# A change to a kernel

A Trainium2 kernel in Tile. Each change is traced through the code before it is run; then its result is given, and at the end why.

## The inputs

From the reference program:

~~~python
D_MODEL = 2048
BATCH = 1
SEQ = 256
DEPTH = 1
CHUNK = 64
CONV_WIDTH = 1024
CONV_K = 3
HG_HEADS = 8
HG_DK = 128
HG_DV = 128
HG_WIDTH = HG_HEADS * HG_DK
HG_CHUNK = 16
ATT_HEADS = 8
ATT_DH = 128
ATT_WIDTH = ATT_HEADS * ATT_DH
ATT_LEFT_CHUNKS = 8
BAND = ATT_LEFT_CHUNKS + 1
MAX_REL_DIST = 256
D_FF = 4 * D_MODEL
PLE_DIM = 256
N_BRANCH = 3
EPS = 1e-6
LB_FLOOR = 1e-30
MASK_VALUE = -1e30
IN_COLS = 3 * CONV_WIDTH + 4 * HG_WIDTH + 3 * ATT_WIDTH + N_BRANCH * D_MODEL
kernel_name = "hybrid_gated_conv_hgrn2_chunkattn_encoder"
_drawn_inputs = setup_inputs
def setup_inputs(seed: int = 0) -> dict:
    key = jax.random.key(seed)
    ks = jax.random.split(key, 20)
    f32 = jnp.float32
    def nrm(k, shape, scale):
        return jax.random.normal(k, shape, f32) * scale
    return {
        "x": nrm(ks[0], (BATCH, SEQ, D_MODEL), 1.0),
        "p": nrm(ks[1], (DEPTH, BATCH, SEQ, PLE_DIM), 1.0),
        "w_in": nrm(ks[2], (DEPTH, D_MODEL, IN_COLS), D_MODEL ** -0.5),
        "conv_w": nrm(ks[3], (DEPTH, CONV_K, CONV_WIDTH), CONV_K ** -0.5),
        "hg_lb_logits": nrm(ks[4], (DEPTH, HG_WIDTH), 0.5),
        "hg_norm_g": 1.0 + nrm(ks[5], (DEPTH, HG_DV), 0.02),
        "att_rel_bias": nrm(ks[6], (DEPTH, ATT_HEADS, 2 * MAX_REL_DIST + 1), 0.2),
        "w_branch": nrm(ks[7], (DEPTH, N_BRANCH, CONV_WIDTH, D_MODEL), CONV_WIDTH ** -0.5),
        "w_o": nrm(ks[8], (DEPTH, D_MODEL, D_MODEL), D_MODEL ** -0.5),
        "w_ff1": nrm(ks[9], (DEPTH, D_MODEL, D_FF), D_MODEL ** -0.5),
        "w_ff2": nrm(ks[10], (DEPTH, D_FF, D_MODEL), D_FF ** -0.5),
        "w_ple_in": nrm(ks[11], (DEPTH, PLE_DIM, D_MODEL), PLE_DIM ** -0.5),
        "w_ple_gate": nrm(ks[12], (DEPTH, D_MODEL, D_MODEL), D_MODEL ** -0.5),
        "g_mix": 1.0 + nrm(ks[13], (DEPTH, D_MODEL), 0.02),
        "g_ff": 1.0 + nrm(ks[14], (DEPTH, D_MODEL), 0.02),
        "g_ple": 1.0 + nrm(ks[15], (DEPTH, D_MODEL), 0.02),
        "g_final": 1.0 + nrm(ks[16], (D_MODEL,), 0.02),
    }
def setup_inputs(seed=0):
    import zlib
    import numpy as np
    out = dict(_drawn_inputs(seed))
    spreads = {}
    factors = {'hg_norm_g': 8.0, 'att_rel_bias': 4.234, 'g_ff': 3.489, 'g_ple': 8.0, 'g_final': 2.904}
    for name, (base, spread) in spreads.items():
        noise = np.random.default_rng([zlib.crc32(name.encode()), seed]).standard_normal(out[name].shape)
        drawn = base * np.exp(spread * noise) if base else spread * noise
        out[name] = __import__('jax').numpy.asarray(drawn.astype(out[name].dtype))
    for name, factor in factors.items():
        out[name] = (out[name] * factor).astype(out[name].dtype)
    return out
~~~

## The kernel

This version passes the check below. Parts that the changes do not touch are left out, as marked.

~~~python
from contextlib import ExitStack
import concourse.bass as bass
import concourse.tile as tile
from concourse import mybir
from concourse._compat import with_exitstack
F32 = mybir.dt.float32
F32R = mybir.dt.float32r
U32 = mybir.dt.uint32
AF = mybir.ActivationFunctionType
ALU = mybir.AluOpType
AX = mybir.AxisListType
P = 128
T = 256
D = 2048
NK = D // P
CW = 1024
DFF = 8192
PLE = 256
EPS = 1e-6
LB_FLOOR = 1e-30
MASK = -1e30
MAX_REL = 256
GH = 4
NFG = 4
FT = DFF // P // NFG
PLE_AT = 1
WARM = 8
NORM_AT = 5
NC = D // 512
TURN_AT = 2
HALF = D // 2
GATES = ((1, "hg"), (2, "at"), (0, "cv"))
SEVEN = (1, 2, 4, 6)
C_CB, C_CC, C_CH, C_HQ, C_HF, C_HI, C_HG, C_AQ, C_AK, C_AV = [1024 * i for i in range(10)]
C_GA, C_GB, C_GC = 10240, 12288, 14336
def units():
    def tile_a(name, row, col, n):
        return [("a", name, row + 1024 * j, col) for j in range(n)]
    def pair_a(name, row, c0, c1):
        return [("a", name, row, c0), ("a", name, row, c1),
                ("a", name, row + 1024, c0), ("a", name, row + 1024, c1)]
    def tile_b(name, col, row=0, n=8):
        return [("b", name, row + 256 * j, col) for j in range(n)]
    def half_b(name, col, row=0, n=8, seven=()):
        for g in range(n):
            r = row + 256 * g
            if g in seven:
                yield "c", name, (r, col), (r, col + 512)
                yield "c", name, (r + P, col + 512), (r + P, col)
            else:
                yield "b", name, r, col
                yield "b", name, r, col + 512
    out = []
    for g in range(2):
        out += tile_b("w_in", C_HI + 512 * g)
        for h in range(4 * g, 4 * g + 4):
            for c in (C_HQ, C_HF, C_HG):
                out += tile_a("w_in", 0, c + P * h, 2)
        for h in range(4 * g, 4 * g + 4):
            for c in (C_AQ, C_AK):
                out += tile_a("w_in", 0, c + P * h, 2)
        out += tile_b("w_in", C_AV + 512 * g)
    for h in range(2):
        out += half_b("w_branch", HALF * h, GATES[0][0] * CW, 4)
    for j, _ in GATES:
        for h in range(2):
            out += half_b("w_in", (C_GA, C_GB, C_GC)[j] + HALF * h, seven=SEVEN)
            if j == GATES[0][0]:
                for i in range(4 * h, 4 * h + 4):
                    for c in (C_CC, C_CH, C_CB):
                        out += tile_a("w_in", 0, c + P * i, 2)
            else:
                out += half_b("w_branch", HALF * h, j * CW, 4)
    for c in range(NC):
        out += tile_b("w_o", 512 * c)
    for f in range(NFG):
        out += pair_a("w_ff1", 0, f * 2048, f * 2048 + P)
        for i in range(2, FT):
            out += tile_a("w_ff1", 0, f * 2048 + P * i, 2)
        for c in range(NC):
            out += tile_b("w_ff2", 512 * c, f * 2048)
            if f == PLE_AT:
                out += tile_b("w_ple_in", 512 * c, 0, 1)
    for c in range(NC):
        out += tile_b("w_ple_gate", 512 * c)
    return out
@with_exitstack
def encoder_kernel(ctx: ExitStack, tc: tile.TileContext, xT, xtok, pT, wst, gains, gfin, convw, lblog,
                   normg, relb, out):
    nc = tc.nc
    V, S, G, PE = nc.vector, nc.scalar, nc.gpsimd, nc.tensor
    cst = ctx.enter_context(tc.tile_pool(name="cst", bufs=1))
    wp = ctx.enter_context(tc.tile_pool(name="wp", bufs=5))
    big = ctx.enter_context(tc.tile_pool(name="big", bufs=1))
    ev = ctx.enter_context(tc.tile_pool(name="ev", bufs=8))
    PS = bass.MemoryType.PSUM
    acc = tc.alloc_tile_pool(name="acc", bufs=4, space=PS, reuse_waits="tile")
    bgp = tc.alloc_tile_pool(name="bgp", bufs=2, space=PS, reuse_waits="tile")
    class Banks:
        def __init__(self, pool, name):
            self.pool, self.name = pool, name
        def tile(self, shape, dtype, name):
            return self.pool.tile(shape, dtype, name=self.name, tag="bank")
    def tt(out_, a, b, op):
        V.tensor_tensor(out_, a, b, op=op)
    gn = cst.tile([P, 3, NK], F32, name="gn")
    zeros = cst.tile([P, P], F32, name="zeros")
    V.memset(zeros, 0.0)
    wz = bgp.tile([P, 512], F32, name="bg")
    for _ in range(WARM):
        PE.matmul(wz[:, 0:P], zeros, zeros, start=True, stop=True)
    warm = cst.tile([P, 2], F32, name="warm")
    V.memset(warm, 1.0)
    S.activation(warm[:, 0:1], warm[:, 1:2], AF.Copy)
    g_mix, g_ff, g_ple = (gn[:, j, :] for j in range(3))
    xr = big.tile([P, NK, T], F32, name="xr", tag="b16", bufs=2)
    class Stream:
        def __init__(self):
            self.n = 0
            self.raw = None
        def whole(self):
            assert self.n % 2 == 0 and self.n >= 8
            raw = wp.tile([P, 2, 1024], F32, name="raw", bufs=3)
            nc.sync.dma_start(raw, wst[self.n // 2].rearrange("p (a b) -> p a b", a=2))
            self.n += 2
            return raw.rearrange("p a b -> p (a b)")
        def unit(self, hi=None, lo=None, adds=False):
            r, half = divmod(self.n, 2)
            if half == 0:
                self.raw = wp.tile([P, 2, 1024], F32, name="raw", bufs=3)
# ... lines 131 to 146 left out
            if hi is None:
                hi = wp.tile([P, 1024], F32R, name="hi")
            if lo is None:
                lo = wp.tile([P, 1024], F32R, name="lo")
# ... lines 151 to 165 left out
    XN = big.tile([P, NK, 512], F32R, name="XN", tag="b32")
    def load_x(k, n):
        nc.sync.dma_start(xr[:, k:k + n, :], xT[:, k:k + n, :])
    def split(dst, src, gain=None):
        if gain is None:
            S.activation(dst[:, 0:T], src, AF.Copy)
            tt(dst[:, T:2 * T], src, dst[:, 0:T].bitcast(F32), ALU.subtract)
        else:
            S.activation(dst[:, 0:T], src, AF.Copy, scale=gain)
            V.scalar_tensor_tensor(dst[:, T:2 * T], src, gain, dst[:, 0:T].bitcast(F32),
                                   op0=ALU.mult, op1=ALU.subtract)
    def wide(name="wide"):
        return ev.tile([P, 512], F32, name=name, tag="w2")
    def narrow(name):
        return wide(name)[:, 0:T]
    stream = Stream()
    nxt = stream.unit
    def mm_a(ps, unit, x, k0, nk=8, first=False, last=False, w0=0):
        hi, lo = unit
        for j in range(nk):
            w = slice(w0 + P * j, w0 + P * j + P)
            k = k0 + j
            PE.matmul(ps, hi[:, w], x[:, k, :], start=first and j == 0, stop=False,
                      skip_group_check=True)
            PE.matmul(ps[:, 0:T], lo[:, w], x[:, k, 0:T], start=False, stop=last and j == nk - 1,
                      skip_group_check=True)
    def joined(ps):
        t = narrow("t")
        S.activation(t, ps[:, T:2 * T], AF.Copy)
        s = narrow("s")
        tt(s, ps[:, 0:T], t, ALU.add)
        return s
    def prod_a(x, n=2):
        ps = acc.tile([P, 512], F32, name="ps")
        for j in range(n):
            mm_a(ps, nxt(), x, 8 * j, first=j == 0, last=j == n - 1)
            if j < n - 1:
                step()
        return joined(ps)
    def prods(x, n):
        p0 = acc.tile([P, 512], F32, name="ps")
        p1 = acc.tile([P, 512], F32, name="ps")
        for j in range(2):
            mm_a(p0, nxt(), x, 8 * j, first=j == 0, last=j == 1)
            mm_a(p1, nxt(), x, 8 * j, first=j == 0, last=j == 1)
            while side:
                step()
        yield 0, joined(p0)
        yield 1, joined(p1)
        for i in range(2, n):
            yield i, prod_a(x)
    side = []
    def step():
        for it in side[:]:
            if next(it, StopIteration) is StopIteration:
                side.remove(it)
    def mm_b(ps, unit, x, k0, t, first=False, last=False):
        hi, lo = unit
        for j in range(2):
            k = k0 + j
            w = slice(512 * j, 512 * j + 512)
            xh, xl = block(x, k, t)
            PE.matmul(ps, xh, hi[:, w], start=first and j == 0, stop=False)
            PE.matmul(ps, xh, lo[:, w], start=False, stop=False)
            PE.matmul(ps, xl, hi[:, w], start=False, stop=last and j == 1)
    def prod_t(x, n=8):
        ps = [acc.tile([P, 512], F32, name="ps") for _ in range(2)]
        for u in range(n):
            unit = nxt()
            for t in range(2):
                mm_b(ps[t], unit, x, 2 * u, t, first=u == 0, last=u == n - 1)
            step()
        return ps
    def mm3(ps, x, w, first=False, last=False):
        PE.matmul(ps, x[0], w[0], start=first, stop=False)
        PE.matmul(ps, x[0], w[1], start=False, stop=False)
        PE.matmul(ps, x[1], w[0], start=False, stop=last)
    def block(x, k, t):
        if isinstance(x, list):
            x, k = x[k // 8], k % 8
        return x[:, k, P * t:P * t + P], x[:, k, T + P * t:T + P * t + P]
    def split_w(w, n):
        hi = wp.tile([P, 1024], F32R, name="hi")
        lo = wp.tile([P, 1024], F32R, name="lo")
        S.activation(hi[:, 0:n], w, AF.Copy)
        tt(lo[:, 0:n], w, hi[:, 0:n].bitcast(F32), ALU.subtract)
        return [(hi[:, a:a + 512], lo[:, a:a + 512]) for a in range(0, n, 512)]
    def seven(c, y, x, k, xs, first, last):
        raw = stream.whole()
        b11, = split_w(raw[:, 0:512], 512)
        mm3(y[0], block(x, k, 0), b11, first, last)
        t13 = p2.tile([P, 1024], F32, name="tw", bufs=2)
        tt(t13, raw[:, 512:1536], raw[:, 0:1024], ALU.subtract)
        b22, b21 = split_w(raw[:, 1024:2048], 1024)
        mm3(c[1], (xs[:, 3, :], xs[:, 7, :]), b22)
        mm3(c[0], block(x, k + 1, 0), b21)
        t24 = p2.tile([P, 1024], F32, name="tw", bufs=2)
        tt(t24[:, 0:512], raw[:, 1024:1536], t13[:, 0:512], ALU.subtract)
        tt(t24[:, 512:1024], raw[:, 1536:2048], t24[:, 0:512], ALU.subtract)
        t1, t3 = split_w(t13, 1024)
        mm3(y[1], (xs[:, 0, :], xs[:, 4, :]), t1, first, last)
        mm3(y[3], (xs[:, 2, :], xs[:, 6, :]), t3, first, last)
        t2, t4 = split_w(t24, 1024)
        mm3(y[2], (xs[:, 1, :], xs[:, 5, :]), t2, first, last)
        mm3(c[2], block(x, k + 1, 1), t4)
    def forms(xs, a):
        f = ev.tile([P, 4, P], F32, name="f", tag="w2")
        tt(f[:, 0, :], a[:, 0, P:T], a[:, 1, P:T], ALU.add)
        tt(f[:, 1, :], f[:, 0, :], a[:, 0, 0:P], ALU.subtract)
        tt(f[:, 2, :], a[:, 0, 0:P], a[:, 0, P:T], ALU.subtract)
        tt(f[:, 3, :], a[:, 1, 0:P], f[:, 1, :], ALU.subtract)
        S.activation(xs[:, 0:4, :], f, AF.Copy)
        tt(xs[:, 4:8, :], f, xs[:, 0:4, :].bitcast(F32), ALU.subtract)
    def prod_h(x, n=8, xs=None, adds=False):
        c = [acc.tile([P, 512], F32, name="ps") for _ in range(4)]
        y = None
        for g in range(n):
            if xs is not None and g in SEVEN:
                if y is None:
                    y = [acc.tile([P, 512], F32, name="ps") for _ in range(4)]
                seven(c, y, x, 2 * g, xs[SEVEN.index(g)], g == SEVEN[0], g == SEVEN[-1])
                step()
            else:
                for h in range(2):
                    unit = nxt(adds=adds and h == 0)
                    for t in range(2):
                        mm_b(c[2 * t + h], unit, x, 2 * g, t, first=g == 0, last=g == n - 1)
                    step()
        if xs is None:
            return c
        o = [wide("o") for _ in range(4)]
        S.activation(o[0], y[0], AF.Copy)
        tt(o[1], y[2], o[0], ALU.add)
        tt(o[2], y[3], o[1], ALU.add)
        tt(o[1], y[1], o[1], ALU.add)
        tt(o[3], y[1], o[2], ALU.add)
        for i in range(4):
            tt(o[i], c[i], o[i], ALU.add)
        return o
    def prod_b(x, dst):
        ps = prod_t(x)
        def evacuate():
            yield
            yield
            for t in range(2):
                S.activation(dst[:, t, :], ps[t], AF.Copy, scale=rcol[:, t:t + 1])
        side.append(evacuate())
    def turn(src, c, put):
        for _ in range(TURN_AT):
            yield
        for q in range(2):
            pt = bgp.tile([P, 2, T], F32, name="bg")
            for b in range(2):
                for t in range(2):
                    PE.transpose(pt[:, b, P * t:P * t + P],
                                 src[t][:, P * (2 * q + b):P * (2 * q + b) + P], ident)
            put(4 * c + 2 * q, pt)
    ident = cst.tile([P, P], F32, name="ident")
    ones_d = cst.tile([P, P], F32, name="ones_d")
    mask1 = cst.tile([P, 64], F32, name="mask1")
    masks = {H: cst.tile([P, 3, 32 // H], F32, name=f"mask{H}") for H in (2, 8, 32)}
    epst = cst.tile([P, 1], F32, name="epst")
# ... lines 328 to 330 left out
    G.affine_select(out=ident, in_=ident, compare_op=ALU.is_equal, fill=0.0, base=0,
                    pattern=[[-1, P]], channel_multiplier=1)
    def block_mask(m, step, lo, n):
        count = m.shape[1]
        G.memset(m, 1.0)
        G.affine_select(out=m, in_=m, compare_op=ALU.is_ge, fill=0.0, base=-lo,
                        pattern=[[-step, count]], channel_multiplier=1)
        G.affine_select(out=m, in_=m, compare_op=ALU.is_ge, fill=0.0, base=lo + n - 1,
                        pattern=[[step, count]], channel_multiplier=-1)
    block_mask(mask1, 2, 0, 1)
    for H, m in masks.items():
        for j in range(3):
            block_mask(m[:, j, :], 4 * H, j * H, H)
    rstd = cst.tile([P, T], F32, name="rstd")
    rcol = cst.tile([P, 2], F32, name="rcol")
    def norm1():
        for _ in range(NORM_AT):
            yield
        a = p1.tile([P, 4, T], F32, name="sq4", tag="aq")
        S.activation(a, xr[:, 0:4, :], AF.Square)
        for r in range(1, 4):
            yield
            b = p1.tile([P, 4, T], F32, name="sq4", tag=("ak", "av")[r % 2])
            S.activation(b, xr[:, 4 * r:4 * r + 4, :], AF.Square)
# ... lines 355 to 360 left out
        pc = bgp.tile([P, 512], F32, name="bg")
# ... lines 362 to 364 left out
    def mean_square(ss):
        pr = bgp.tile([P, 512], F32, name="bg")
        PE.matmul(pr[:, 0:T], ones_d, ss, start=True, stop=True)
        return pr[:, 0:T]
    yhg = big.tile([P, 8, 512], F32R, name="yhg", tag="b16", bufs=2)
    yat = big.tile([P, 8, 512], F32R, name="yat", tag="b16", bufs=2)
    p1 = tc.alloc_tile_pool(name="p1", bufs=1, reuse_waits="tile")
    def scaled(dst):
        tt(dst, prod_a(XN), rstd, ALU.mult)
        step()
    cw = cst.tile([P, 3, 8], F32, name="cw")
    lbl = cst.tile([P, 8], F32, name="lbl")
    ng = cst.tile([P, 1], F32, name="ng")
    lb = cst.tile([P, 8], F32, name="lb")
    le = cst.tile([P, 8], F32, name="le")
    lr = cst.tile([P, 8], F32, name="lr")
    lbf = cst.tile([P, 8], F32, name="lbf")
    oml = cst.tile([P, 8], F32, name="oml")
    def small_inputs():
        nc.sync.dma_start(cw, convw)
        nc.sync.dma_start(lbl, lblog)
        nc.sync.dma_start(ng, normg)
        tt(lb, lbl, lbl, ALU.subtract)
        S.activation(le, lb, AF.Exp)
        V.reciprocal(lr, le)
        tt(le, le, lr, ALU.mult)
        tt(lb, le, le, ALU.subtract)
        V.tensor_scalar(lbf, lb, LB_FLOOR, None, op0=ALU.max)
        V.tensor_scalar(oml, lb, -1.0, 1.0, op0=ALU.mult, op1=ALU.add)
    def hgrn(g, W, q, f, k, sg, v):
        n8 = 2 * GH
        AT = p1.tile([P, n8, P], F32, name="AT")
        X = p1.tile([P, GH, P], F32, name="X")
# ... lines 398 to 400 left out
        def scores(t):
            pl = bgp.tile([P, GH, T], F32, name="pl", bufs=1)
            for h in range(GH):
                PE.matmul(pl[:, h, 0:192], k[:, h, P * t:P * t + P], W[:, 2 * h + t, :],
                          start=True, stop=True)
            return pl, AT[:, GH * t:GH * t + GH, :]
# ... lines 407 to 423 left out
        tot = p1.tile([P, GH * T // 2], F32, name="tot2")
        tt(tot, f2[:, :, 0], f2[:, :, 1], ALU.mult)
        for H in (2, 8, 32):
# ... lines 427 to 430 left out
            def over(a, m):
                return a.to_broadcast([P, a.shape[1], m, H])
# ... lines 433 to 436 left out
            if H < 32:
                u = p1.tile([P, n, 2], F32, name=f"u{H}")
                nt = p1.tile([P, n], F32, name=f"tot{4 * H}")
# ... lines 440 to 442 left out
            else:
                u = p1.tile([P, n, 2], F32, name=f"u{H}")
# ... lines 445 to 467 left out
        pl = bgp.tile([P, GH, P], F32, name="bg")
# ... lines 469 to 473 left out
        os = p1.tile([P, 2, GH, P], F32, name="os", tag="W")
        ms = p1.tile([P, 2, GH], F32, name="ms")
        for t in range(2):
            po = bgp.tile([P, GH, P], F32, name="bg")
# ... lines 478 to 491 left out
        for t in range(2):
            c = slice(P * t, P * t + P)
            pt = bgp.tile([P, GH, P], F32, name="bg")
# ... lines 495 to 503 left out
    def attention(h, q, k, sT):
        yield
        scale = P ** -0.5
        bias = p1.tile([P, T], F32, name="bias", bufs=2)
        nc.sync.dma_start(bias, relb[h])
        G.memset(bias[0:64, 192:256], MASK)
        ps = bgp.tile([P, 512], F32, name="bg")
        PE.matmul(ps[:, 0:P], q[:, 0:P], k[:, 0:P], start=True, stop=True)
        PE.matmul(ps[:, P:384], q[:, P:T], k, start=True, stop=True)
        s = p1.tile([P, 384], F32, name="s_at", bufs=2)
# ... lines 514 to 517 left out
        st = p1.tile([P, 8], F32, name="st", bufs=2)
# ... lines 519 to 528 left out
        pt = bgp.tile([P, 512], F32, name="bg")
# ... lines 530 to 533 left out
    for g in range(2):
        hv = p1.tile([P, 2, 512], F32, name="hv")
        hq = p1.tile([P, GH, T], F32, name="hq")
        hw = p1.tile([P, 2 * GH, 192], F32, name="W")
        hf = p1.tile([P, GH, T], F32, name="hf")
        hk = p1.tile([P, GH, T], F32, name="hk")
        hs = p1.tile([P, GH, T], F32, name="hs")
# ... lines 541 to 543 left out
        for j in range(GH):
# ... lines 545 to 547 left out
            step()
            z = narrow("z")
            scaled(z)
            S.activation(hf[:, j, :], z, AF.Sigmoid)
            V.tensor_scalar(hf[:, j, :], hf[:, j, :], oml[:, h:h + 1], lbf[:, h:h + 1],
                            op0=ALU.mult, op1=ALU.add)
            S.activation(hk[:, j, :], z, AF.Sigmoid, scale=-1.0)
            V.tensor_scalar(hk[:, j, :], hk[:, j, :], oml[:, h:h + 1], None, op0=ALU.mult)
            z = narrow("z")
            scaled(z)
            S.activation(hs[:, j, :], z, AF.Sigmoid)
            tt(hs[:, j, :], hs[:, j, :], z, ALU.mult)
        side.append(hgrn(g, hw, hq, hf, hk, hs, hv))
        av = p1.tile([P, 2, 512], F32, name="av")
        aq = p1.tile([P, GH, T], F32, name="aq")
        ak = p1.tile([P, GH, T], F32, name="ak")
        aw = p1.tile([P, GH, 384], F32, name="aw")
        for j in range(GH):
            scaled(aq[:, j, :])
            scaled(ak[:, j, :])
            side.append(attention(GH * g + j, aq[:, j, :], ak[:, j, :], aw[:, j, :]))
        prod_b(XN, av)
        while side:
            step()
        for j in range(GH):
            po = bgp.tile([P, 512], F32, name="bg")
            v0, v1 = (av[:, t, P * j:P * j + P] for t in range(2))
            PE.matmul(po[:, 0:T], v0, aw[:, j, 0:T], start=True, stop=False,
                      skip_group_check=True)
            PE.matmul(po[:, P:T], v1, aw[:, j, T:384], start=False, stop=True,
                      skip_group_check=True)
            split(yat[:, GH * g + j, :], po[:, 0:T])
    p1.release()
    bgp.release()
    acc.release()
    psum = tc.alloc_tile_pool(name="psum", bufs=8, space=PS, reuse_waits="tile")
    acc, bgp = Banks(psum, "ps"), Banks(psum, "bg")
    late = tc.alloc_tile_pool(name="late", bufs=1, reuse_waits="tile")
    p2 = tc.alloc_tile_pool(name="p2", bufs=1, reuse_waits="tile")
    XS = [p2.tile([P, 8, P], F32R, name=f"XS{i}") for i in range(len(SEVEN))]
    def rescale():
        for g in range(NK // 2):
            hi, lo = (XN[:, 2 * g:2 * g + 2, a:a + T] for a in (0, T))
            a = ev.tile([P, 2, T], F32, name="a", tag="w2")
            tt(a, hi.bitcast(F32), lo.bitcast(F32), ALU.add)
            tt(a, a, rstd[:, None, :].to_broadcast([P, 2, T]), ALU.mult)
            S.activation(hi, a, AF.Copy)
            tt(lo, a, hi.bitcast(F32), ALU.subtract)
            yield
            if g in SEVEN:
                forms(XS[SEVEN.index(g)], a)
            yield
    m = p2.tile([P, 2, D], F32, name="m")
    side.append(rescale())
    for h in range(2):
        for q, b in enumerate(prod_h(yhg, 4, adds=True)):
            c = HALF * h + 512 * (q % 2)
            S.activation(m[:, q // 2, c:c + 512], b, AF.Copy)
    while side:
        step()
    ycv = late.tile([P, 8, 512], F32R, name="ycv", tag="c16")
    def conv(i):
        u = p2.tile([P, 2 * T], F32, name="u")
        y = narrow("z")
        G.memset(u[:, 0:2], 0.0)
        cc = prod_a(XN)
        step()
        tt(u[:, 2:T + 2], prod_a(XN), cc, ALU.mult)
        step()
        V.tensor_scalar(y, u[:, 2:T + 2], cw[:, 2, i:i + 1], None, op0=ALU.mult)
        V.scalar_tensor_tensor(y, u[:, 1:T + 1], cw[:, 1, i:i + 1], y, op0=ALU.mult, op1=ALU.add)
        V.scalar_tensor_tensor(y, u[:, 0:T], cw[:, 0, i:i + 1], y, op0=ALU.mult, op1=ALU.add)
        tt(y, prod_a(XN), y, ALU.mult)
        step()
        split(ycv[:, i, :], y)
    M = [None] * 2
    def put_m(k, pt):
        k, m = k % 8, M[k // 8]
        hi = m[:, k:k + 2, 0:T]
        S.activation(hi, pt, AF.Copy)
        tt(m[:, k:k + 2, T:2 * T], pt, hi.bitcast(F32), ALU.subtract)
    for i, (_, y) in enumerate(GATES):
        for h in range(2):
            sg = prod_h(XN, xs=XS)
            for s in sg:
                S.activation(s, s, AF.Sigmoid)
            ps = prod_h({"at": yat, "cv": ycv}[y], 4) if i else None
            for t in range(2):
                for n in range(2):
                    c = HALF * h + 512 * n
                    dst, s = m[:, t, c:c + 512], sg[2 * t + n]
                    if i == 0:
                        tt(dst, dst, s, ALU.mult)
                    else:
                        tt(s, ps[2 * t + n], s, ALU.mult)
                        tt(dst, dst, s, ALU.add)
            if i == 0:
                for c in range(4 * h, 4 * h + 4):
                    conv(c)
            if i == 2:
                M[h] = big.tile([P, 8, 512], F32R, name=f"M{h}", tag="b16", bufs=2)
                for c in (2 * h, 2 * h + 1):
                    side.append(turn([m[:, t, 512 * c:512 * c + 512] for t in range(2)], c, put_m))
    while side:
        step()
    p2.release()
    hh = late.tile([P, 2, D], F32, name="hh", tag="c16")
    for t in range(2):
        nc.sync.dma_start(hh[:, t, :], xtok[:, t, :])
    XF = big.tile([P, NK, 512], F32R, name="XF", tag="b32")
    def put_split(dst, gain):
        def put(k, pt):
            for b in range(2):
                split(dst[:, k + b, :], pt[:, b, :], gain[:, k + b:k + b + 1])
        return put
    def chunk(c, t):
        return hh[:, t, 512 * c:512 * c + 512]
    def add_square(ss, c, t):
        junk = wide()
        S.activation(junk, chunk(c, t), AF.Square, accum_out=ss[:, t, c:c + 1])
    def mean_rows(dst, ss, t):
        V.tensor_reduce(dst[:, t:t + 1], ss[:, t, :], axis=AX.X, op=ALU.add)
        V.tensor_scalar(dst[:, t:t + 1], dst[:, t:t + 1], 1.0 / D, EPS, op0=ALU.mult, op1=ALU.add)
    ss = cst.tile([P, 2, NC], F32, name="ss")
    for c in range(NC):
        ps = prod_t(M)
        for t in range(2):
            tt(chunk(c, t), ps[t], chunk(c, t), ALU.add)
        side.append(turn([chunk(c, t) for t in range(2)], c, put_split(XF, g_ff)))
        for t in range(2):
            add_square(ss, c, t)
    r2 = cst.tile([P, 2], F32, name="r2")
    for t in range(2):
        mean_rows(r2, ss, t)
    V.reciprocal(r2, r2)
    pf = tc.alloc_tile_pool(name="pf", bufs=1, reuse_waits="tile")
    gf = pf.tile([P, D], F32, name="gf")
    p3 = tc.alloc_tile_pool(name="p3", bufs=1, reuse_waits="tile")
    A = [big.tile([P, FT // 2, 512], F32R, name="A0", tag="b16", bufs=2),
         p3.tile([P, FT // 2, 512], F32R, name="A1")]
    pr = p3.tile([P, 2, T], F32, name="pr")
    nc.sync.dma_start(pr, pT)
    nc.sync.dma_start(gf, gfin.to_broadcast([P, D]))
    PX = p3.tile([P, 2, 512], F32R, name="PX")
    for k in range(2):
        split(PX[:, k, :], pr[:, k, :])
    pe = big.tile([P, 2, D], F32, name="pe", tag="b16", bufs=2)
    for f in range(NFG):
        for i, s in prods(XF, FT):
            u = narrow("z")
            V.scalar_tensor_tensor(u, s, 0.0, s, op0=ALU.max, op1=ALU.mult)
            split(A[i // 8][:, i % 8, :], u)
        if f == NFG - 1:
            XG = big.tile([P, NK, 512], F32R, name="XG", tag="b32")
        for c in range(NC):
            ps = prod_t(A)
            for t in range(2):
                V.scalar_tensor_tensor(chunk(c, t), ps[t], r2[:, t:t + 1], chunk(c, t),
                                       op0=ALU.mult, op1=ALU.add)
            if f == NFG - 1:
                side.append(turn([chunk(c, t) for t in range(2)], c, put_split(XG, g_ple)))
                for t in range(2):
                    add_square(ss, c, t)
            if f == PLE_AT:
                ps = prod_t(PX, 1)
                for t in range(2):
                    S.activation(pe[:, t, 512 * c:512 * c + 512], ps[t], AF.Copy)
    r3 = cst.tile([P, 2], F32, name="r3")
    ss2 = cst.tile([P, 2, NC], F32, name="ss2")
    rf = cst.tile([P, 2], F32, name="rf")
    def inverse_rms(dst, ss, t):
        mean_rows(dst, ss, t)
        S.activation(dst[:, t:t + 1], dst[:, t:t + 1], AF.Sqrt)
        V.reciprocal(dst[:, t:t + 1], dst[:, t:t + 1])
    def gated(c, t, ps):
        sg = wide()
        S.activation(sg, ps, AF.Sigmoid, scale=r3[:, t:t + 1])
        tt(sg, sg, pe[:, t, 512 * c:512 * c + 512], ALU.mult)
        tt(chunk(c, t), chunk(c, t), sg, ALU.add)
        add_square(ss2, c, t)
    def write(t):
        c = NC - 1
        V.scalar_tensor_tensor(chunk(c, t), chunk(c, t), rf[:, t:t + 1], gf[:, 512 * c:D],
                               op0=ALU.mult, op1=ALU.mult)
        nc.sync.dma_start(out[:, t, 512 * c:D], chunk(c, t))
        for i in range(c):
            if i % 2:
                V.tensor_scalar(chunk(i, t), chunk(i, t), rf[:, t:t + 1], None, op0=ALU.mult)
            else:
                S.activation(chunk(i, t), chunk(i, t), AF.Copy, scale=rf[:, t:t + 1])
            nc.sync.dma_start(out[:, t, 512 * i:512 * i + 512], chunk(i, t))
    for t in range(2):
        inverse_rms(r3, ss, t)
    for c in range(NC - 1):
        ps = prod_t(XG)
        for t in range(2):
            gated(c, t, ps[t])
            tt(chunk(c, t), chunk(c, t), gf[:, 512 * c:512 * c + 512], ALU.mult)
    p3.release()
    p4 = tc.alloc_tile_pool(name="p4", bufs=1, reuse_waits="tile")
    his = p4.tile([P, 6, 1024], F32R, name="his")
    los = big.tile([P, 4, 1024], F32R, name="los", tag="b16", bufs=2)
    los2 = p4.tile([P, 2, 1024], F32R, name="los2")
    ps = [acc.tile([P, 512], F32, name="ps") for _ in range(2)]
    us = []
    for u in range(8):
        us.append(nxt(his[:, u, :], los[:, u, :] if u < 4 else los2[:, u - 4, :]) if u < 6 else nxt())
        mm_b(ps[0], us[u], XG, 2 * u, 0, first=u == 0, last=u == 7)
    gated(NC - 1, 0, ps[0])
    for u in range(8):
        mm_b(ps[1], us[u], XG, 2 * u, 1, first=u == 0, last=u == 7)
    inverse_rms(rf, ss2, 0)
    write(0)
    gated(NC - 1, 1, ps[1])
    inverse_rms(rf, ss2, 1)
    write(1)
    p4.release()
    pf.release()
    late.release()
    psum.release()
def kernel(**inputs):
    import numpy as np
# ... lines 770 to 772 left out
    w = {k: a[k].reshape(-1, a[k].shape[-1]) for k in
         ("w_in", "w_branch", "w_o", "w_ff1", "w_ff2", "w_ple_in", "w_ple_gate")}
    us = units()
    assert len(us) % 2 == 0
    wst = np.empty((len(us) // 2, P, 2, 1024), np.float32)
    for n, (kind, name, *at) in enumerate(us):
        m, dst = w[name], wst[n // 2, :, n % 2, :]
        if kind == "a":
            r, c = at
            dst.reshape(P, 8, P)[:] = m[r:r + 1024, c:c + P].reshape(8, P, P).transpose(1, 0, 2)
        elif kind == "c":
            for i, (r, c) in enumerate(at):
# ... lines 785 to 788 left out
    def feature_major(m, n):
        return np.ascontiguousarray(m.reshape(T, n, P).transpose(2, 1, 0))
    def token_major(m):
        return np.ascontiguousarray(m.reshape(2, P, -1).transpose(1, 0, 2))
    def per_partition(v, n):
        return v.reshape(n, P).T
# ... lines 795 to 809 left out
    args = [nc.dram_tensor(k, v.shape, F32, kind="ExternalInput").ap() for k, v in arrays.items()]
    out = nc.dram_tensor("out", (P, 2, D), F32, kind="ExternalOutput").ap()
# ... lines 812 to 817 left out
~~~

## The check

Each version is built for the chip and then run in the instruction-level simulator with its race detector on. The run must end, and the outputs must be finite and agree with the reference within bounds. A version can fail by a data race, a semaphore race, a deadlock, NaN or inf, wrong values, a read of memory that it has not written, or a refusal by the build. The simulator fills memory that was never written with NaN and refuses most reads of bytes that still belong to an earlier tile. Tile gives a tile its slot at its first write; tiles of one tag take their slots in the order in which the code first writes them, while other ready work may be reordered; a deadlock over slots is found when the kernel is built. The race detector takes semaphore waits and drains, with what follows from them, as order. Queue order serves between TensorE's matmuls and transposes, except in the row-tile case below; on another engine it does not order a compute instruction's write after an earlier compute instruction's read, whatever the distance. It also counts as data races, when nothing orders them, two engines on one PSUM bank and 32-partition quadrant, reads included; two matmuls from different row tiles of one tiling mode into one bank and quadrant; and two Pool instructions in which different Q7 cores both read or both write the same 16 partitions, the cores being counted from each operand's start partition. A wait on an engine's compute instruction covers its earlier compute instructions. Most reads of SBUF or PSUM bytes last written under another tensor's name are refused, padding included.

## Change 1, to the kernel above

~~~diff
--- before.py
+++ after.py
@@ -23,7 +23,6 @@
 GH = 4
 NFG = 4
 FT = DFF // P // NFG
-PLE_AT = 1
 WARM = 8
 NORM_AT = 5
 NC = D // 512
@@ -31,14 +30,12 @@
 HALF = D // 2
 GATES = ((1, "hg"), (2, "at"), (0, "cv"))
 SEVEN = (1, 2, 4, 6)
+SEVEN_FF = (2, 4)
 C_CB, C_CC, C_CH, C_HQ, C_HF, C_HI, C_HG, C_AQ, C_AK, C_AV = [1024 * i for i in range(10)]
 C_GA, C_GB, C_GC = 10240, 12288, 14336
 def units():
     def tile_a(name, row, col, n):
         return [("a", name, row + 1024 * j, col) for j in range(n)]
-    def pair_a(name, row, c0, c1):
-        return [("a", name, row, c0), ("a", name, row, c1),
-                ("a", name, row + 1024, c0), ("a", name, row + 1024, c1)]
     def tile_b(name, col, row=0, n=8):
         return [("b", name, row + 256 * j, col) for j in range(n)]
     def half_b(name, col, row=0, n=8, seven=()):
@@ -73,14 +70,13 @@
                 out += half_b("w_branch", HALF * h, j * CW, 4)
     for c in range(NC):
         out += tile_b("w_o", 512 * c)
+    for c in range(NC):
+        out += tile_b("w_ple_in", 512 * c, 0, 1)
     for f in range(NFG):
-        out += pair_a("w_ff1", 0, f * 2048, f * 2048 + P)
-        for i in range(2, FT):
-            out += tile_a("w_ff1", 0, f * 2048 + P * i, 2)
-        for c in range(NC):
-            out += tile_b("w_ff2", 512 * c, f * 2048)
-            if f == PLE_AT:
-                out += tile_b("w_ple_in", 512 * c, 0, 1)
+        for h in range(2):
+            out += half_b("w_ff1", f * 2048 + HALF * h, seven=SEVEN_FF)
+        for h in range(2):
+            out += half_b("w_ff2", HALF * h, f * 2048, seven=SEVEN_FF)
     for c in range(NC):
         out += tile_b("w_ple_gate", 512 * c)
     return out
@@ -92,7 +88,7 @@
     cst = ctx.enter_context(tc.tile_pool(name="cst", bufs=1))
     wp = ctx.enter_context(tc.tile_pool(name="wp", bufs=5))
     big = ctx.enter_context(tc.tile_pool(name="big", bufs=1))
-    ev = ctx.enter_context(tc.tile_pool(name="ev", bufs=8))
+    ev = ctx.enter_context(tc.tile_pool(name="ev", bufs=7))
     PS = bass.MemoryType.PSUM
     acc = tc.alloc_tile_pool(name="acc", bufs=4, space=PS, reuse_waits="tile")
     bgp = tc.alloc_tile_pool(name="bgp", bufs=2, space=PS, reuse_waits="tile")
@@ -202,18 +198,6 @@
             if j < n - 1:
                 step()
         return joined(ps)
-    def prods(x, n):
-        p0 = acc.tile([P, 512], F32, name="ps")
-        p1 = acc.tile([P, 512], F32, name="ps")
-        for j in range(2):
-            mm_a(p0, nxt(), x, 8 * j, first=j == 0, last=j == 1)
-            mm_a(p1, nxt(), x, 8 * j, first=j == 0, last=j == 1)
-            while side:
-                step()
-        yield 0, joined(p0)
-        yield 1, joined(p1)
-        for i in range(2, n):
-            yield i, prod_a(x)
     side = []
     def step():
         for it in side[:]:
@@ -254,12 +238,12 @@
         raw = stream.whole()
         b11, = split_w(raw[:, 0:512], 512)
         mm3(y[0], block(x, k, 0), b11, first, last)
-        t13 = p2.tile([P, 1024], F32, name="tw", bufs=2)
+        t13 = twp.tile([P, 1024], F32, name="tw", bufs=2)
         tt(t13, raw[:, 512:1536], raw[:, 0:1024], ALU.subtract)
         b22, b21 = split_w(raw[:, 1024:2048], 1024)
         mm3(c[1], (xs[:, 3, :], xs[:, 7, :]), b22)
         mm3(c[0], block(x, k + 1, 0), b21)
-        t24 = p2.tile([P, 1024], F32, name="tw", bufs=2)
+        t24 = twp.tile([P, 1024], F32, name="tw", bufs=2)
         tt(t24[:, 0:512], raw[:, 1024:1536], t13[:, 0:512], ALU.subtract)
         tt(t24[:, 512:1024], raw[:, 1536:2048], t24[:, 0:512], ALU.subtract)
         t1, t3 = split_w(t13, 1024)
@@ -276,29 +260,34 @@
         tt(f[:, 3, :], a[:, 1, 0:P], f[:, 1, :], ALU.subtract)
         S.activation(xs[:, 0:4, :], f, AF.Copy)
         tt(xs[:, 4:8, :], f, xs[:, 0:4, :].bitcast(F32), ALU.subtract)
-    def prod_h(x, n=8, xs=None, adds=False):
+    def prod_h(x, n=8, xs={}, adds=False, into=None):
         c = [acc.tile([P, 512], F32, name="ps") for _ in range(4)]
-        y = None
+        y = o = None
         for g in range(n):
-            if xs is not None and g in SEVEN:
+            if g in xs:
                 if y is None:
                     y = [acc.tile([P, 512], F32, name="ps") for _ in range(4)]
-                seven(c, y, x, 2 * g, xs[SEVEN.index(g)], g == SEVEN[0], g == SEVEN[-1])
+                seven(c, y, x, 2 * g, xs[g], g == min(xs), g == max(xs))
                 step()
-            else:
-                for h in range(2):
-                    unit = nxt(adds=adds and h == 0)
-                    for t in range(2):
-                        mm_b(c[2 * t + h], unit, x, 2 * g, t, first=g == 0, last=g == n - 1)
-                    step()
-        if xs is None:
+                continue
+            for h in range(2):
+                unit = nxt(adds=adds and h == 0)
+                for t in range(2):
+                    mm_b(c[2 * t + h], unit, x, 2 * g, t, first=g == 0, last=g == n - 1)
+                step()
+            if xs and g > max(xs) and o is None:
+                o = [wide("o") for _ in range(4)]
+                S.activation(o[0], y[0], AF.Copy)
+                tt(o[1], y[2], o[0], ALU.add)
+                tt(o[2], y[3], o[1], ALU.add)
+                tt(o[1], y[1], o[1], ALU.add)
+                tt(o[3], y[1], o[2], ALU.add)
+                if into:
+                    for i in range(4):
+                        tt(into[i], into[i], o[i], ALU.add)
+                    o = into
+        if not xs:
             return c
-        o = [wide("o") for _ in range(4)]
-        S.activation(o[0], y[0], AF.Copy)
-        tt(o[1], y[2], o[0], ALU.add)
-        tt(o[2], y[3], o[1], ALU.add)
-        tt(o[1], y[1], o[1], ALU.add)
-        tt(o[3], y[1], o[2], ALU.add)
         for i in range(4):
             tt(o[i], c[i], o[i], ALU.add)
         return o
@@ -310,8 +299,8 @@
             for t in range(2):
                 S.activation(dst[:, t, :], ps[t], AF.Copy, scale=rcol[:, t:t + 1])
         side.append(evacuate())
-    def turn(src, c, put):
-        for _ in range(TURN_AT):
+    def turn(src, c, put, at=TURN_AT):
+        for _ in range(at):
             yield
         for q in range(2):
             pt = bgp.tile([P, 2, T], F32, name="bg")
@@ -584,7 +573,8 @@
     acc, bgp = Banks(psum, "ps"), Banks(psum, "bg")
     late = tc.alloc_tile_pool(name="late", bufs=1, reuse_waits="tile")
     p2 = tc.alloc_tile_pool(name="p2", bufs=1, reuse_waits="tile")
-    XS = [p2.tile([P, 8, P], F32R, name=f"XS{i}") for i in range(len(SEVEN))]
+    twp = p2
+    XS = {g: p2.tile([P, 8, P], F32R, name=f"XS{g}") for g in SEVEN}
     def rescale():
         for g in range(NK // 2):
             hi, lo = (XN[:, 2 * g:2 * g + 2, a:a + T] for a in (0, T))
@@ -595,7 +585,7 @@
             tt(lo, a, hi.bitcast(F32), ALU.subtract)
             yield
             if g in SEVEN:
-                forms(XS[SEVEN.index(g)], a)
+                forms(XS[g], a)
             yield
     m = p2.tile([P, 2, D], F32, name="m")
     side.append(rescale())
@@ -655,10 +645,24 @@
     for t in range(2):
         nc.sync.dma_start(hh[:, t, :], xtok[:, t, :])
     XF = big.tile([P, NK, 512], F32R, name="XF", tag="b32")
-    def put_split(dst, gain):
+    def put_split(dst, gain=None, xs={}):
         def put(k, pt):
-            for b in range(2):
-                split(dst[:, k + b, :], pt[:, b, :], gain[:, k + b:k + b + 1])
+            d, i = (dst[k // 8], k % 8) if isinstance(dst, list) else (dst, k)
+            if gain is not None and k // 2 not in xs:
+                for b in range(2):
+                    split(d[:, i + b, :], pt[:, b, :], gain[:, k + b:k + b + 1])
+                return
+            hi = d[:, i:i + 2, 0:T]
+            if k // 2 in xs:
+                a = ev.tile([P, 2, T], F32, name="a", tag="w2")
+                for b in range(2):
+                    g = 1.0 if gain is None else gain[:, k + b:k + b + 1]
+                    S.activation(a[:, b, :], pt[:, b, :], AF.Copy, scale=g)
+                pt = a
+            S.activation(hi, pt, AF.Copy)
+            tt(d[:, i:i + 2, T:2 * T], pt, hi.bitcast(F32), ALU.subtract)
+            if k // 2 in xs:
+                forms(xs[k // 2], pt)
         return put
     def chunk(c, t):
         return hh[:, t, 512 * c:512 * c + 512]
@@ -668,57 +672,67 @@
     def mean_rows(dst, ss, t):
         V.tensor_reduce(dst[:, t:t + 1], ss[:, t, :], axis=AX.X, op=ALU.add)
         V.tensor_scalar(dst[:, t:t + 1], dst[:, t:t + 1], 1.0 / D, EPS, op0=ALU.mult, op1=ALU.add)
+    def inverse_rms(dst, ss, t):
+        mean_rows(dst, ss, t)
+        S.activation(dst[:, t:t + 1], dst[:, t:t + 1], AF.Sqrt)
+        V.reciprocal(dst[:, t:t + 1], dst[:, t:t + 1])
+    p3 = tc.alloc_tile_pool(name="p3", bufs=1, reuse_waits="tile")
+    PX = p3.tile([P, 2, 512], F32R, name="PX")
+    pr = ev.tile([P, 2, T], F32, name="pr", tag="w2")
+    nc.sync.dma_start(pr, pT)
+    for k in range(2):
+        split(PX[:, k, :], pr[:, k, :])
     ss = cst.tile([P, 2, NC], F32, name="ss")
     for c in range(NC):
         ps = prod_t(M)
         for t in range(2):
             tt(chunk(c, t), ps[t], chunk(c, t), ALU.add)
-        side.append(turn([chunk(c, t) for t in range(2)], c, put_split(XF, g_ff)))
-        for t in range(2):
             add_square(ss, c, t)
+    pe = big.tile([P, 2, D], F32, name="pe", tag="b16", bufs=2)
+    XFS = {g: p3.tile([P, 8, P], F32R, name=f"XFS{g}") for g in SEVEN_FF}
+    put_xf = put_split(XF, g_ff, XFS)
     r2 = cst.tile([P, 2], F32, name="r2")
     for t in range(2):
-        mean_rows(r2, ss, t)
-    V.reciprocal(r2, r2)
-    pf = tc.alloc_tile_pool(name="pf", bufs=1, reuse_waits="tile")
-    gf = pf.tile([P, D], F32, name="gf")
-    p3 = tc.alloc_tile_pool(name="p3", bufs=1, reuse_waits="tile")
+        inverse_rms(r2, ss, t)
+    def turn_xf(c):
+        hs = [wide("hs") for _ in range(2)]
+        for t in range(2):
+            S.activation(hs[t], chunk(c, t), AF.Copy, scale=r2[:, t:t + 1])
+        return turn(hs, c, put_xf, 0)
+    for c in range(NC):
+        ps = prod_t(PX, 1)
+        for t in range(2):
+            V.tensor_copy(pe[:, t, 512 * c:512 * c + 512], ps[t])
+        if c >= 2:
+            for _ in turn_xf(c - 2):
+                pass
+    side.append(turn_xf(2))
+    side.append(turn_xf(3))
+    twp = p3
     A = [big.tile([P, FT // 2, 512], F32R, name="A0", tag="b16", bufs=2),
          p3.tile([P, FT // 2, 512], F32R, name="A1")]
-    pr = p3.tile([P, 2, T], F32, name="pr")
-    nc.sync.dma_start(pr, pT)
-    nc.sync.dma_start(gf, gfin.to_broadcast([P, D]))
-    PX = p3.tile([P, 2, 512], F32R, name="PX")
-    for k in range(2):
-        split(PX[:, k, :], pr[:, k, :])
-    pe = big.tile([P, 2, D], F32, name="pe", tag="b16", bufs=2)
+    AS = {g: p3.tile([P, 8, P], F32R, name=f"AS{g}") for g in SEVEN_FF}
     for f in range(NFG):
-        for i, s in prods(XF, FT):
-            u = narrow("z")
-            V.scalar_tensor_tensor(u, s, 0.0, s, op0=ALU.max, op1=ALU.mult)
-            split(A[i // 8][:, i % 8, :], u)
+        for h in range(2):
+            o = prod_h(XF, xs=XFS)
+            for s in o:
+                S.activation(s, s, AF.Relu)
+                S.activation(s, s, AF.Square)
+            for n in range(2):
+                side.append(turn([o[n], o[2 + n]], 2 * h + n, put_split(A, None, AS), 3))
         if f == NFG - 1:
             XG = big.tile([P, NK, 512], F32R, name="XG", tag="b32")
-        for c in range(NC):
-            ps = prod_t(A)
-            for t in range(2):
-                V.scalar_tensor_tensor(chunk(c, t), ps[t], r2[:, t:t + 1], chunk(c, t),
-                                       op0=ALU.mult, op1=ALU.add)
+        for h in range(2):
+            prod_h(A, xs=AS, into=[chunk(2 * h + n, t) for t in range(2) for n in range(2)])
             if f == NFG - 1:
-                side.append(turn([chunk(c, t) for t in range(2)], c, put_split(XG, g_ple)))
-                for t in range(2):
-                    add_square(ss, c, t)
-            if f == PLE_AT:
-                ps = prod_t(PX, 1)
-                for t in range(2):
-                    S.activation(pe[:, t, 512 * c:512 * c + 512], ps[t], AF.Copy)
+                for c in (2 * h, 2 * h + 1):
+                    side.append(turn([chunk(c, t) for t in range(2)], c, put_split(XG, g_ple),
+                                     3))
+                    for t in range(2):
+                        add_square(ss, c, t)
     r3 = cst.tile([P, 2], F32, name="r3")
     ss2 = cst.tile([P, 2, NC], F32, name="ss2")
     rf = cst.tile([P, 2], F32, name="rf")
-    def inverse_rms(dst, ss, t):
-        mean_rows(dst, ss, t)
-        S.activation(dst[:, t:t + 1], dst[:, t:t + 1], AF.Sqrt)
-        V.reciprocal(dst[:, t:t + 1], dst[:, t:t + 1])
     def gated(c, t, ps):
         sg = wide()
         S.activation(sg, ps, AF.Sigmoid, scale=r3[:, t:t + 1])
@@ -736,6 +750,10 @@
             else:
                 S.activation(chunk(i, t), chunk(i, t), AF.Copy, scale=rf[:, t:t + 1])
             nc.sync.dma_start(out[:, t, 512 * i:512 * i + 512], chunk(i, t))
+    p3.release()
+    pf = tc.alloc_tile_pool(name="pf", bufs=1, reuse_waits="tile")
+    gf = pf.tile([P, D], F32, name="gf")
+    nc.sync.dma_start(gf, gfin.to_broadcast([P, D]))
     for t in range(2):
         inverse_rms(r3, ss, t)
     for c in range(NC - 1):
@@ -743,7 +761,6 @@
         for t in range(2):
             gated(c, t, ps[t])
             tt(chunk(c, t), chunk(c, t), gf[:, 512 * c:512 * c + 512], ALU.mult)
-    p3.release()
     p4 = tc.alloc_tile_pool(name="p4", bufs=1, reuse_waits="tile")
     his = p4.tile([P, 6, 1024], F32R, name="his")
     los = big.tile([P, 4, 1024], F32R, name="los", tag="b16", bufs=2)
~~~

### Trace

1. Diff, in order.
- Constants and `units`: `PLE_AT` and `pair_a` go; `SEVEN_FF = (2, 4)`; `w_ple_in` follows `w_o`; both feed-forward weights become `half_b` with `seven`.
- `ev` goes from 8 to 7 slots of tag "w2"; `prods` goes.
- `seven` takes `tw` from `twp`; `prod_h` takes a dict `xs`, forms `o` inside the loop and accepts `into`.
- `turn` gains `at`; XS becomes a dict; `put_split` gains forms.
- p3 opens earlier with PX, XFS, A1, AS and tw; `pr` moves to "w2"; `pe` is written before A0; `r2` becomes an inverse root.
- FF1 and FF2 run through `prod_h`; p3 closes before pf opens.

2. Does the weight stream still match its consumption? Each `tile_b("w_ple_in", 512 * c, 0, 1)` is one unit, four in all, and `prod_t(PX, 1)` draws one in each of four trips after `w_o`. FF1 emits, per f and h, two units per g for 8 g. `prod_h` draws two by `nxt`, or two by `whole` at g = 2 and 4. `whole` asserts `self.n % 2 == 0`; `w_o` adds 32, PLE 4, and every g adds 2, so parity is kept. The rows of FF2 are `f*2048 + 256*g`, which fits k = 2g. The order agrees from first to last; the unprinted part of `unit` is left out.

3. Space. Old p2: XS 4×4096 + tw 8192 + m 16384 + u 2048 = 43008, with ev 16384: 59392. New p3: PX 4096 + XFS 8192 + A1 16384 + AS 8192 + tw 8192 = 45056, with ev 14336: 59392. The rest at that time is the same: wp 24576 + 20480 + 20480, big 32768 + 32768, late 16384, cst about 3.9 KB as printed. The total is about 210,700 bytes against about 208 KiB. The new peak equals the old p2 peak byte for byte. In the p4 phase, pf 8192 + his 24576 + los2 8192 = 40960 is smaller. Pools nest: p3 is released before pf is allocated, then p4, pf, late.

4. `prod_h` with XFS. g = 0: `first=g == 0` starts all four c. g = 2: y is made, `g == min(xs)` starts each y by one mm3. g = 4: `g == max(xs)` stops them. g = 5: the units run, then `g > max(xs) and o is None` forms o from y. g = 7 stops c. The additions to c inside `seven` carry no start. With SEVEN, max is 6, so o is formed at g = 7, after the last write to y. An empty xs returns c, as the branch calls need. Every vector add takes one PSUM operand, as the Trainium skill's PSUM page demands.

5. Could seven "w2" slots deadlock? Gate phase: four o live through the branch product, which uses no "w2"; conv holds y, cc, t and s after sg is consumed. FF1: four o wait for their turns. With `at` 3, steps 1 and 2 come in g = 0, steps 3 and 4 in g = 1; at step 4 both turns finish. The worst is c = 2, q = 0: four o plus `a` plus `f` in `forms`, six of seven. The new o appear only at g = 5, by which time those are gone. Start of FF1: `turn_xf(2)` and `turn_xf(3)` hold four hs, plus a and f: six. FF2's o are added into the chunks at g = 5 and end there. Lines in hgrn, attention and norm1 are left out.

6. PSUM has eight banks under one tag. At step 4 of a product there are c 4 and up to four pt, each emptied by its put; y is first written at g = 2. After g = 5 the y banks free. At the start of FF1, f = 0, the first step comes after c[0] and c[2], then four pt, then c[1] and c[3]: eight at most. No bank waits for a later instruction in code order.

7. Are operands written before they are read? `put` receives k = 4c + 2q, so key k//2 = 2 is c = 1, q = 0 and key 4 is c = 2, q = 0. XF: turns 0 and 1 are consumed in the PLE loop (k 0 to 7); turns 2 and 3 run at the first step of FF1, after g = 0's first unit, which reads k 0 and 1. XFS[4] exists before g = 4. A: h = 0 turns write k 0 to 7 during FF1 h = 1; h = 1 turns write k 8 to 15 at the end of g = 1 of FF2 h = 0, and k 8 is first read at g = 4.

8. XG: turns c = 0, 1 run within FF2 h = 1. Turns c = 2, 3 remain in `side` and run in `prod_t(XG)` with one step per u: the fourth follows u = 3. Unit u = 4 reads k = 8, written just before it. This is exact, with no step to spare, yet in order. These turns touch XG and, in `split`, no p3 bytes, so `p3.release()` before them takes nothing from them.

9. Does the algebra hold? `turn_xf` scales each token by r2 = 1/sqrt(mean + EPS), then `g_ff` is applied; Relu and Square then contain the factor that the old code applied after FF2 as 1/(mean + EPS). `into` is ordered t then n, index 2t + n, like c[2t + h]. `[o[n], o[2 + n]]` gives t = 0, 1 of column block n, and chunk 2h + n names it correctly. `forms` receives a of shape [P, 2, T] for k and k + 1, as in rescale. The chunks receive o first and c last; FF2 has no remaining scaling.

10. Shared tags in big. b16: pe is first written after `prod_t(M)` has ended, A0 after it, los after A0's last FF2 read, while pe stays. b32: XN, XF, XG succeed each other; XG's first write follows XF's last FF1 read. `ss` is rewritten in all eight columns at f = 3 before `inverse_rms(r3, ss, t)`. The name `twp` becomes p3 before the first FF1 `seven`, and none runs between.

11. Engine legality: `V.tensor_copy(pe..., ps[t])` reads PSUM by VectorE, which is allowed; the Pool engine gets no new work. In `put`, ScalarE reads pt and writes hi, and VectorE's subtraction needs hi, so the two do not meet on one bank. All two-input vector operands start at partition 0, so the quadrant warning of the Trainium skill's VectorE page does not bite.

12. Weighing: no fault was found. The riskiest new access is the read of XG block 8 at u = 4, closed by the fourth `step()` after u = 3; next is the "w2" count of six, closed by turns ending at g = 1. What remains open is the left-out use of ev with seven slots. The forecast is a pass.

Verdict before the run: it passes the check (chance of passing: 85 in 100).

### Result

The version passed the check. It also gave the right result on a Trainium2 chip.

## Why change 1 passed

A near version deadlocked:

~~~text
DeadlockException: Deadlock detected!
Tile bg_8891 (needed by I-8892, InstMatmult from kernel.py::309) is waiting for a slot of tag 'bank' of pool 'psum' (bufs=8); all of that tag's slots are held by ps_8771, ps_8772, ps_8773, ps_8774, ps_8843, ps_8844, ps_8845, ps_8846.
Tile hi_9217 (needed by I-9219, InstActivation from kernel.py::234) is waiting for a slot of tag 'hi' (without tag= or offset=, a tile's tag is its name) of pool 'wp' (bufs=5); all of that tag's slots are held by hi_9136, hi_9152, hi_9170, hi_9186, hi_9208.
[cut]
~~~

From that version to this one:

~~~diff
--- before.py
+++ after.py
@@ -720,5 +720,5 @@
                 S.activation(s, s, AF.Square)
             for n in range(2):
-                side.append(turn([o[n], o[2 + n]], 2 * h + n, put_split(A, None, AS), 4 + n))
+                side.append(turn([o[n], o[2 + n]], 2 * h + n, put_split(A, None, AS), 3))
         if f == NFG - 1:
             XG = big.tile([P, NK, 512], F32R, name="XG", tag="b32")
@@ -728,5 +728,5 @@
                 for c in (2 * h, 2 * h + 1):
                     side.append(turn([chunk(c, t) for t in range(2)], c, put_split(XG, g_ple),
-                                     4 + c % 2))
+                                     3))
                     for t in range(2):
                         add_square(ss, c, t)
~~~

The tightest place is the eight PSUM banks that "ps" and "bg" share under `tag="bank"`. In the feed-forward's `prod_h`, four `c` banks are held from g = 0 to the end, and four `y` banks from `seven` at g = 2 until `o` is formed at g = 5. From g = 2 until then no bank is left for `turn`.

With 3, `turn` yields three times and does all its transposes on the fourth `step()`. Two steps at g = 0 and two at g = 1 make that the end of g = 1, before `y` is allocated: four `c` plus at most four "bg".

The near version's `4 + n` and `4 + c % 2` put the turns at the fifth and sixth steps; the fifth follows `seven` at g = 2. The message fits: bg_8891 waits while ps_8771 to ps_8774 and ps_8843 to ps_8846, likely `c` and `y`, hold all eight. In this phase only `turn` makes "bg" tiles. Full banks alone only delay a turn. What closes the cycle is cut from the message: by the code, the new `o` that free `y` likely queue in "w2" behind the waiting turns' `a`, and the full "hi" slots are likely work stuck behind.

The second hunk also keeps another order: at 4, the c = 2 turn would write XG after u = 4, which reads block 8 (not run, the build stopped first).

The rule comes from the message and the code: a tile waits until a slot of its tag is free.

The trace in hindsight. Step 6 decides it: four `c` and up to four pt at the fourth step, with "y is first written at g = 2". Step 8 recounts correctly too: three yields, the fourth step after u = 3, block 8 read at u = 4. Step 12 names that XG read and the "w2" count as riskiest, and leaves out the full bank count that the near version broke.

Step 4 has a false wording: "Every vector add takes one PSUM operand". The adds of `o[i]` into `into[i]` take none; the true statement is at most one. Step 6's "No bank waits for a later instruction in code order" is false outside the feed-forward: in the last gate, `turn` with `TURN_AT = 2` runs at the third step, after `seven` at g = 1, so its bank waits for `y`, freed at g = 7. That passes because `put_m` takes no "w2" slot and `o` does not wait for the turn. Step 11's reason covers only the branch of `put` that names `hi`: in the `split` branch ScalarE at b = 1 and VectorE at b = 0 read one bank with no `hi` between them, and the build's ordering of two engines on one bank keeps them apart.

Steps 2 and 5 leave `unit` and the uses of `ev` in left-out lines open. The pass settles for the checker that the stream and seven slots suffice; the chip also gave the right result.

To carry over. When work deferred by a step count takes PSUM slots of a tag that the surrounding product shares, count the steps up to where the product takes its second set of banks, and check that the deferred work runs before it, or that what frees those banks does not depend on that work.
